# A change to a kernel

A Trainium2 kernel in raw Bass. Each change is traced through the code before it is run; then its result is given, and at the end why.

## The inputs

From the reference program:

~~~python
D_MODEL = 1024
BATCH = 1
SEQ = 1024
DEPTH = 1
DEC_BATCH = 1
DEC_SEQ = 512
PAST_LEN = 128
HEAD_DIM = 64
DIFF_HEADS = 4
DIFF_QK_DIM = HEAD_DIM
DIFF_V_DIM = 2 * HEAD_DIM
GQA_HEADS = 8
GQA_KV_HEADS = 2
GQA_GROUP = GQA_HEADS // GQA_KV_HEADS
DIFF_WIDTH = DIFF_HEADS * DIFF_V_DIM
GQA_WIDTH = GQA_HEADS * HEAD_DIM
MIX_WIDTH = DIFF_WIDTH + GQA_WIDTH
COL_SIZES = (DIFF_HEADS * 2 * DIFF_QK_DIM,
             DIFF_HEADS * 2 * DIFF_QK_DIM,
             DIFF_HEADS * DIFF_V_DIM,
             GQA_HEADS * HEAD_DIM,
             GQA_KV_HEADS * HEAD_DIM,
             GQA_KV_HEADS * HEAD_DIM)
IN_COLS = sum(COL_SIZES)
SPLITS = [int(v) for v in np.cumsum(COL_SIZES)[:-1]]
ROPE_THETA = 500000.0
PARTIAL_ROPE_DIM = HEAD_DIM // 4
AXIAL_THETA = 10000.0
GRID_W = 64
Q_BLOCK = 128
N_MEM = 256
XATTN_HEADS = 4
XATTN_HEAD_DIM = D_MODEL // XATTN_HEADS
D_FF = 2816
CONV_WIDTH = 3
EPS = 1e-6
kernel_name = "hybrid_diff_gqa2d_memxattn_convffn_encoder"
def setup_inputs(seed: int = 0) -> dict:
    key = jax.random.key(seed)
    ks = jax.random.split(key, 26)
    f32 = jnp.float32
    def nrm(k, shape, scale):
        return jax.random.normal(k, shape, f32) * scale
    def gain(k, shape):
        return 1.0 + 0.02 * jax.random.normal(k, shape, f32)
    L = DEPTH
    return {
        "x_prompt": nrm(ks[0], (BATCH, SEQ, D_MODEL), 1.0),
        "x_sample": nrm(ks[1], (DEC_BATCH, DEC_SEQ, D_MODEL), 1.0),
        "mem_prompt": nrm(ks[2], (BATCH, N_MEM, D_MODEL), 1.0),
        "mem_sample": nrm(ks[3], (DEC_BATCH, N_MEM, D_MODEL), 1.0),
        "norm_mix_g": gain(ks[4], (L, D_MODEL)),
        "w_in": nrm(ks[5], (L, D_MODEL, IN_COLS), D_MODEL ** -0.5),
        "lambda_q1": nrm(ks[6], (L, DIFF_QK_DIM), 0.1),
        "lambda_k1": nrm(ks[7], (L, DIFF_QK_DIM), 0.1),
        "lambda_q2": nrm(ks[8], (L, DIFF_QK_DIM), 0.1),
        "lambda_k2": nrm(ks[9], (L, DIFF_QK_DIM), 0.1),
        "diff_subln_g": gain(ks[10], (L, DIFF_V_DIM)),
        "gqa_q_norm_g": gain(ks[11], (L, HEAD_DIM)),
        "gqa_k_norm_g": gain(ks[12], (L, HEAD_DIM)),
        "w_out": nrm(ks[13], (L, MIX_WIDTH, D_MODEL), MIX_WIDTH ** -0.5),
        "norm_xattn_g": gain(ks[14], (L, D_MODEL)),
        "norm_mem_g": gain(ks[15], (L, D_MODEL)),
        "w_xq": nrm(ks[16], (L, D_MODEL, D_MODEL), D_MODEL ** -0.5),
        "w_xkv": nrm(ks[17], (L, D_MODEL, 2 * D_MODEL), D_MODEL ** -0.5),
        "w_xo": nrm(ks[18], (L, D_MODEL, D_MODEL), D_MODEL ** -0.5),
        "norm_ffn_g": gain(ks[19], (L, D_MODEL)),
        "w_up": nrm(ks[20], (L, D_MODEL, 2 * D_FF), D_MODEL ** -0.5),
        "conv_w": nrm(ks[21], (L, CONV_WIDTH, 2 * D_FF), 0.5),
        "conv_b": nrm(ks[22], (L, 2 * D_FF), 0.02),
        "w_down": nrm(ks[23], (L, D_FF, D_MODEL), D_FF ** -0.5),
        "final_norm_g": gain(ks[24], (D_MODEL,)),
    }
def setup_inputs(seed=0):
    import zlib
    import numpy as np
    out = dict(_drawn_inputs(seed))
    spreads = {}
    factors = {'norm_mix_g': 2.926,
     'lambda_q1': 3.896,
     'lambda_k2': 8.0,
     'diff_subln_g': 4.718,
     'gqa_q_norm_g': 8.0,
     'gqa_k_norm_g': 8.0,
     'norm_xattn_g': 8.0,
     'norm_mem_g': 8.0,
     'norm_ffn_g': 5.308,
     'conv_b': 4.883,
     'final_norm_g': 2.858}
    for name, (base, spread) in spreads.items():
        noise = np.random.default_rng([zlib.crc32(name.encode()), seed]).standard_normal(out[name].shape)
        drawn = base * np.exp(spread * noise) if base else spread * noise
        out[name] = __import__('jax').numpy.asarray(drawn.astype(out[name].dtype))
    for name, factor in factors.items():
        out[name] = (out[name] * factor).astype(out[name].dtype)
    return out
~~~

## The kernel

This version passes the check below. Parts that the changes do not touch are left out, as marked.

~~~python
import itertools
import math
from collections import deque, namedtuple
from contextlib import ExitStack
import numpy as np
import concourse.bass as bass
from concourse import mybir
F32 = mybir.dt.float32
F32R = mybir.dt.float32r
ALU = mybir.AluOpType
ACT = mybir.ActivationFunctionType
AX = mybir.AxisListType
# ... lines 13 to 26 left out
X_HEADS = 4
# ... lines 28 to 121 left out
        self.after = {}
# ... lines 123 to 125 left out
        self.after[kind, what] = (engine, [o for o in after if o])
# ... lines 127 to 178 left out
def plan(pairs, bounds):
# ... lines 180 to 223 left out
    for i in range(NU * NT):
# ... lines 225 to 251 left out
        late = [("key_out", (X_HEADS - 1, 1)), ("value_store", (X_HEADS - 1, 3)), ("value_store", (X_HEADS - 1, 2))] if i == NT else []
        put("POOL", done + (2.2 if diff else 0.8), 0.85 if diff else 0.6, "v_split", (i,), ("nat", (i,)), *late)
# ... lines 254 to 353 left out
    before = [p for p in pairs if p.unit == NU - 2][-1]
# ... lines 355 to 1155 left out
TPC = BANK // P
EB = X_HD // P
XU = X_HEADS * CH
KB = 1024
FLOOR = 17056
H_AT = [64 * KB, 96 * KB, 128 * KB]
SAMPLE = range(SEQS[0] // P, NT)
XO_TILES = [0, 1, 2, 3, 8, 9, 10, 11, 4, 5, 6, 7]
LAST = FT - 1
ST = len(SAMPLE)
PTILES = SEQS[0] // P
S_DOWNS, P_DOWNS = 2 * ST, 2 * PTILES
HK = KT // 2
PRODUCTS = ("w11", "s2", "s1", "w12", "s3", "w22", "s4")
PARTNER = {"w11": "h11", "s2": "t2", "s1": "t1", "w12": "h21", "s3": "t3", "w22": "t4", "s4": "h22"}
PRODUCT_BANK = {"w11": 2, "w12": 2, "s2": 3, "s3": 3, "s1": 0, "s4": 0, "w22": 1}
NP = len(PRODUCTS)
H_OPERANDS = {"h11": (64, 0), "h21": (72, 8), "h22": (80, 24), "t1": (16, 88), "t2": (96, 104), "t3": (112, 120), "t4": (128, 136)}
W_OPERANDS = {"w11": 184, "s2": 160, "s1": 180, "w22": 164, "w12": 168, "s4": 168, "s3": 188}
DOWN_SLOTS = (152, 192, 156)
EDGE = 3 * P
SAMPLE_WEAVE = {3: (0, 1), 4: (2, 3), 5: (4, 5), 6: (6,), 7: (7,)}
PAIRS = (FT - 2) // 2
SUMMED = FT + PAIRS
BLOCKS = ("s2", "s4", "s3", "s1")
DOWN_BLOCKS = ("t1", "t3", "t4", "t2")
DOWNS = ("p7", "p4", "p1", "p6", "p5", "p3", "p2")
ND, FIRST_DOWNS = len(DOWNS), 16
LEAVES = (2, 3, 0, 1)
PAIR_DOWNS = 4 * ND
OPENS = ("p7", "p1", "p2")
LEFT = {"p7": "s3", "p4": "a22", "p1": "a11", "p6": "s2", "p5": "s1", "p3": "s4", "p2": "a12"}
DOWN_WEIGHT = {"p7": "t3", "p4": "t4", "p1": "b11", "p6": "t2", "p5": "t1", "p3": "b22", "p2": "b21"}
LANDS = {"p7": (1, 1), "p4": (1, 0), "p1": (0, 0), "p6": (1, 0), "p5": (1, 1), "p3": (0, 1), "p2": (0, 0)}
S_ORDER = ("p7", "p1", "p4", "p6", "p5", "p2", "p3")
S_LEFT = [LEFT[p] for p in S_ORDER]
SUM_ORDER = ("s3", "s1", "s2", "s4")
S_SLOTS = (172, 176, 188)
S_PER = 2 * ND
S_REST = S_PER * PAIRS
S_ALL = S_REST + 2 * S_DOWNS
S_WEIGHTS = ND * PAIRS + 4
S_WEAVE = ({1: "p7", 3: "p1", 5: "p4", 7: "p6"}, {1: "p5", 3: "p2", 5: "p3"})
def operand_order():
# ... lines 1200 to 1207 stand in the diff
def slot_of(i, name):
    return "w11" if (i, name) == (LAST, "s4") else name
FIRST_SUMS, FIRST_LOWS, PER_TURN = 2, 7, 3
def operand_steps(i):
    first = PER_TURN * (i - FIRST_SUMS)
    if i < FIRST_SUMS:
        return range(0)
    if i < FIRST_LOWS:
        return range(first, 4 * HK if i == FIRST_LOWS - 1 else first + PER_TURN)
    first = 4 * HK + PER_TURN * (i - FIRST_LOWS)
    return range(first, min(first + PER_TURN, 4 * HK + HK * len(H_OPERANDS)))
BY_POOL = (0,)
END_BANKS = [4, 5, 6, 7, 2, 3, 1]
LATE_BLOCKS = 3
BLOCK_BEHIND = {0: ("m_load", (NT - 1,)), 1: ("m_load", (NT - 1,)), **{z: ("m_load", (NT + 1,)) for z in range(SUMMED - LATE_BLOCKS, SUMMED)}}
def rest_plan():
    still = {e: 0.0 for e in ("PE", "DVE", "ACT", "POOL", "SP")}
    steps = Plan({}, {**still, "DVE": 0.4}, still, {"PE": 0.4, "DVE": 0.1, "ACT": 0.1, "POOL": 0.12}, {})
    put = steps.put
    both = 2 * NT
    def unit_at(u):
        return 141 + 17.4 * u
    def tile_at(t):
        return 11.8 * t if t < NT else unit_at(XU - 1) + 6 + 11.8 * (t - NT)
    for k in range(2):
        put("SP", 0.1 + k, 0.5, "x_load", (k,))
    for t in range(both):
        xo, j = t >= NT, t % NT
        b = tile_at(t)
        if t >= 2:
            old = []
            if not xo:
                if t >= 4:
                    old = [("y_store", (t - 4,)), ("scale", (t - 4,))]
            else:
                old = [("y_store", (XO_TILES[j],))]
                old += [("y_store", (t - 3,)), ("scale", (t - 3,))] if j >= 3 else [("q", (XU - 1 if j == 2 else XU - 4, 1, 1))]
            put("SP", b - 18, 0.5, "x_load", (t,), *old)
        if t >= EARLY:
            old = []
            early = 20 if t == NT else 0
            if xo:
                room = ("q", (XU - 4 if j == 0 else XU - 1, 1, 1)) if j < 3 else ("acc", (t - 2, 3))
# ... lines 1251 to 1281 left out
        late = [("pv", (XU - 1, 1))] if t == NT + TPC else []
        put("ACT", done + 6.7, 1.0, "h_hi", (t,), ("norm_turn", (t,)), *late)
# ... lines 1284 to 1362 left out
def rest_phase(nc, block, a, key_scratch, value_scratch, mix_scratch, o_scratch, x1, x2, sums, x_rows, y_rows, ident, half,
# ... lines 1364 to 1366 left out
    with ExitStack() as ctx:
# ... lines 1368 to 1400 left out
        s_at = {"s3": 148 * KB, "a11": 150 * KB, "a22": 196 * KB, "s2": 198 * KB, "s1": 200 * KB, "a12": 202 * KB, "s4": TOP}
        b_hi, b_lo = [{n: sb(f"b_{n}_{z}", [P, HB], int(at + d), F32R) for n, at in s_at.items()} for z, d in (("hi", 0), ("lo", KB))]
        b_raw = {"a11": s_g[0][:, 0:HB], "a12": s_g[1][:, 0:HB], "a22": s_g[1][:, HB:BANK],
                 **{n: sb(f"b_{n}_raw", [P, HB], int(s_at[n] + KB))[:, :] for n in ("s3", "s2", "s1", "s4")}}
# ... lines 1405 to 1421 left out
        a_hi = {n: sb(f"a_{n}_hi", [P, BANK], int(at), F32R) for n, at in
                (("s3", -13 * KB), ("a22", -15 * KB), ("a11", -11 * KB), ("s2", -13 * KB), ("s1", -9 * KB), ("s4", -5 * KB), ("a12", -15 * KB))}
        a_at = {"s3": -11 * KB, "a22": TOP, "a11": 196 * KB, "s2": 198 * KB, "s1": -7 * KB, "s4": -3 * KB, "a12": 200 * KB}
        a_lo = {n: sb(f"a_{n}_lo", [P, BANK], int(at), F32R) for n, at in a_at.items()}
        halves = [[g[:, c * BANK:(c + 1) * BANK] for c in range(2)] for g in g_raw]
        a_raw = {"a11": halves[0][0], "s2": halves[0][1], "a12": halves[1][0], "a22": halves[1][1],
                 **{n: sb(f"a_{n}_raw", [P, BANK], int(a_at[n]))[:, :] for n in ("s3", "s1", "s4")}}
# ... lines 1429 to 1479 left out
        s_room, row_sum_done, row_mean, row_rstd, s_out = (sem(n) for n in ("s_room", "row_sum_done", "row_mean", "row_rstd", "s_out"))
# ... lines 1481 to 1495 left out
        scaled, out_a, out_b, y_sent = (sem(n) for n in ("scaled", "out_a", "out_b", "y_sent"))
        ready_at = {step: n + 1 for n, step in enumerate(operand_order())}
        down_at = {step: S_WEIGHTS + n for n, step in enumerate(down_order())}
        all_weights = S_WEIGHTS + len(down_at)
# ... lines 1500 to 1538 left out
        def _(sp):
# ... lines 1540 to 1659 left out
                    sp.dma_start(gain[:, :], a["norm_ffn_g"][0].partition_broadcast(P)).then_inc(gain_loaded, 16)
                elif kind == "up_load":
                    s, = what
                    if s == 0:
                        sp.wait_ge(recycled, 1)
                        sp.wait_ge(pv_done, EB * XU)
                    sp.dma_start(stage[s][:, :], a["w_up_units"][s * FT]).then_inc(stage_loaded[s], 16)
            def load(i, s):
                sp.wait_ge(w_split[s], i)
                sp.dma_start(stage[s][:, :], a["w_up_units"][i + s * FT]).then_inc(stage_loaded[s], 16)
            def load_s(m, p):
                n = s_weight(m, p)
                if n >= 3:
                    sp.wait_ge(s_down, 2 * (n - 2) if n <= ND * PAIRS + 2 else S_REST + ST)
                if m >= PAIRS:
                    src = a["w_down"][0][m * P:(m + 1) * P, p * BANK:(p + 1) * BANK]
                elif DOWN_WEIGHT[p] in DOWN_BLOCKS:
                    src = sums[FT + m][DOWN_BLOCKS.index(DOWN_WEIGHT[p])]
                else:
                    f, c = 2 * m + int(DOWN_WEIGHT[p][1]) - 1, int(DOWN_WEIGHT[p][2]) - 1
                    src = a["w_down"][0][f * P:(f + 1) * P, c * BANK:(c + 1) * BANK]
                sp.dma_start(sd_raw[n % 3][:, :], src).then_inc(wd_in[n % 3], 16)
            def load_operand(i, name):
                if i == 0 and name in ("s1", "w11"):
                    sp.wait_ge(w_split[0 if name == "s1" else 1], FT)
                elif i == 0 and name == "s3":
                    sp.wait_ge(s_down, S_REST + S_DOWNS)
                elif i == 0 and name != "s4":
                    sp.wait_ge(up_done, 2 * LAST + (1 if name == "s2" else 2))
                elif name == "s4":
                    sp.wait_ge(op_done, done_at(i, "w11" if i == LAST else "w12"))
                elif name == "w12":
                    sp.wait_ge(op_done, done_at(i - 1, "s4"))
                else:
                    sp.wait_ge(op_done, done_at(i - 1, name))
                if name in BLOCKS:
                    src = sums[i][BLOCKS.index(name)]
                else:
                    unit, cols = i + FT * (name[1] == "2"), slice(0, BANK) if name[2] == "1" else slice(BANK, D)
                    src = a["w_up_units"][unit][:, cols]
                sp.dma_start(wop_raw[slot_of(i, name)][:, :], src).then_inc(op_in[name], 16)
            def load_down(m, p):
                n = down_at[m, p]
                if n == S_WEIGHTS:
                    sp.wait_ge(up_done, 2 * LAST + 1)
                elif n < S_WEIGHTS + 3:
                    sp.wait_ge(y_sent, 16 * (n - S_WEIGHTS))
                else:
                    sp.wait_ge(pair_down, 4 * (n - S_WEIGHTS - 2))
                if m == FT - 2:
                    src = a["w_down"][0][m * P:(m + 1) * P, p * BANK:(p + 1) * BANK]
                elif DOWN_WEIGHT[p] in DOWN_BLOCKS:
                    src = sums[FT + m][DOWN_BLOCKS.index(DOWN_WEIGHT[p])]
                else:
                    f, c = 2 * m + int(DOWN_WEIGHT[p][1]) - 1, int(DOWN_WEIGHT[p][2]) - 1
                    src = a["w_down"][0][f * P:(f + 1) * P, c * BANK:(c + 1) * BANK]
                sp.dma_start(wd_raw[n % 3][:, :], src).then_inc(wd_in[n % 3], 16)
            def load_last(c):
                sp.wait_ge(op_done, done_at(LAST, "w11"))
                sp.dma_start(we_raw[c][:, :], a["w_down"][0][LAST * P:(LAST + 1) * P, c * BANK:(c + 1) * BANK]).then_inc(we_in, 16)
            def load_rows(t):
                sp.dma_start(x_p[:, t, :], x2[t * P:(t + 1) * P, :]).then_inc(rows_loaded, 16)
            def send_sample(t):
                sp.wait_ge(s_out, LEAVES.index(t) + 1)
                sp.dma_start(y_rows(SAMPLE[t]), x_s[t][:, :]).then_inc(*((y_sent, 16) if t < 2 else (s_room, 16)))
            load(1, 0)
            load(1, 1)
            sp.wait_ge(norm_turned, both)
            for s in range(3):
                sp.wait_ge(y_stored_xo[s], 16 * (NT // 3))
            for z in range(2):
                sp.wait_ge(block_out[z], 16 * 4 * (SUMMED // 2))
            for t in range(ST):
                sp.dma_start(x_s[t][:, :], x2[SAMPLE[t] * P:(SAMPLE[t] + 1) * P, :]).then_inc(rows_loaded, 16)
            load_s(0, "p7")
            load_s(0, "p1")
            load(2, 0)
            load_s(0, "p4")
            for i in range(1, FT):
                m = i // 2 - 1
                if i + 1 < FT:
                    load(i + 1, 1)
                if i == LAST:
                    load_s(FT - 2, 0)
                    load_s(FT - 2, 1)
                elif i % 2 == 0:
                    load_s(m, "p6")
                    load_s(m, "p5")
                elif i > 1:
                    load_s(m + 1, "p7")
                    load_s(m + 1, "p1")
                if i + 2 < FT:
                    load(i + 2, 0)
                if i % 2 == 0:
                    load_s(m, "p2")
                    load_s(m, "p3")
                elif 1 < i < LAST:
                    load_s(m + 1, "p4")
            load_operand(0, "s1")
            load_operand(0, "w11")
            load_s(FT - 1, 0)
            load_operand(0, "s2")
            load_s(FT - 1, 1)
            load_operand(0, "w22")
            load_operand(0, "w12")
            load_operand(0, "s3")
            sp.wait_ge(up_done, 2 * FT)
            sp.dma_start(gain_s[:, :], a["final_norm_g"].partition_broadcast(P)).then_inc(s_room, 16)
            for i in range(FT):
                more = i < LAST
                if more:
                    for name in ("w11", "s2", "s1"):
                        load_operand(i + 1, name)
                m, even = i // 2, i % 2 == 0
                load_operand(i, "s4")
                if i == LAST:
                    load_last(0)
                    load_last(1)
                    load_down(FT - 2, 0)
                    load_down(FT - 2, 1)
                elif even and i:
                    load_down(m - 1, DOWNS[3])
                elif i > 1:
                    load_down(m, DOWNS[0])
                elif i == 1:
                    for t in range(3):
                        load_rows(t)
                if more:
                    load_operand(i + 1, "s3")
                    if even and i:
                        load_down(m - 1, DOWNS[4])
                    elif i > 1:
                        load_down(m, DOWNS[1])
# ... lines 1793 to 1798 stand in the diff
                            load_rows(t)
                    if even and i:
                        load_down(m - 1, DOWNS[5])
                    load_operand(i + 1, "w12")
                    if i == 0:
                        send_sample(2)
# ... lines 1805 to 1813 stand in the diff
                        load_down(m, DOWNS[2])
            sp.wait_ge(op_done, done_at(LAST, "s2"))
            sp.dma_start(gain_p[:, :], a["final_norm_g"].partition_broadcast(P)).then_inc(last_gain, 16)
            for m, scaled_by, count in ((0, out_b, 1), *((m, out_a, m) for m in range(1, PTILES - 1))):
                sp.wait_ge(scaled_by, count)
                sp.dma_start(y_rows(m), x_p[:, m, :]).then_inc(y_sent, 16)
            for c in range(2):
                cols = slice(c * BANK, (c + 1) * BANK)
                sp.wait_ge(out_a, PTILES - 1 + c)
                sp.dma_start(y_rows(PTILES - 1)[:, cols], x_p[:, PTILES - 1, cols]).then_inc(y_sent, 16)
            sp.wait_ge(y_sent, 16 * (NT - 1))
            sp.wait_ge(s_room, 16 * 3)
        @block.gpsimd
        def _(pool):
            steps = 0
            for _, kind, what in order["POOL"]:
                if kind == "rstd":
                    t, = what
                    pool.wait_ge(mean_done, t + 1)
                    if t >= 2:
                        pool.wait_ge(normed_done, t - 1)
                    nc.gpsimd.tensor_tensor(stat[:, t % 2, 1:2], stat[:, t % 2, 0:1], half[:, 0:1], ALU.pow).then_inc(rstd_done, 1)
                elif kind == "wxq_split":
                    h, part = what
                    if h == 0 and part == 0:
                        pool.wait_ge(*done.merged)
                        for stored in done.stored:
                            pool.wait_ge(*stored)
                    pool.wait_ge(wxq_loaded[h % 2], 16 * (h // 2 + 1))
                    two = slice(2 * part, 2 * part + 2)
                    raw, hi = wxq_raw[h % 2][:, two, :], wxq_hi[h % 2][:, two, :]
                    nc.gpsimd.tensor_scalar(hi, raw, 1.0, 1.0, ALU.mult, ALU.mult).then_inc(pool_step, 1)
                    steps += 1
                    pool.wait_ge(pool_step, steps)
                    nc.gpsimd.tensor_tensor(wxq_lo[h % 2][:, two, :], raw, f32(hi), ALU.subtract).then_inc(wxq_split, 1)
                elif kind in ("k_split", "v_split"):
                    h, part = what
                    if kind == "k_split":
                        pool.wait_ge(k_loaded[h % 2], 16 * (h // 2 + 1))
                        hi, lo, raw = (z[h % 2][:, part, :] for z in (k_hi, k_lo, k_raw))
                    else:
                        pool.wait_ge(v_loaded[h % 2], 16 * (h // 2 + 1))
                        hi, lo, raw = (z[h % 2][:, 2 * part:2 * part + 2, :] for z in (v_hi, v_lo, v_raw))
# ... lines 1857 to 1885 left out
            def b_sums(m, name):
                if name == "s3" or name == "s1":
# ... lines 1888 to 1893 left out
                x, y, op = {"s3": (a11, a21, ALU.subtract), "s1": (a21, a22, ALU.add), "s2": (b_raw["s1"], a11, ALU.subtract),
                            "s4": (a12, b_raw["s2"], ALU.subtract)}[name]
                nc.gpsimd.tensor_tensor(b_raw[name], x, y, op).then_inc(a_sum, 1)
            def low(i, name):
                slot = slot_of(i, name)
                pool.wait_ge(op_hi, ready_at[name, i])
                nc.gpsimd.tensor_tensor(wop_lo[slot][:, :], wop_raw[slot][:, :], f32(wop_hi[slot][:, :]), ALU.subtract).then_inc(op_ready, 1)
            def a_sums(m, name):
# ... lines 1902 to 1904 left out
                elif name == "s1":
# ... lines 1906 to 1908 left out
                else:
                    pool.wait_ge(a_sum, sum_of(m, name) - 1)
                    if m and name == "s4":
                        pool.wait_ge(pair_down, pair_at(m - 1, "p3"))
                (a11, a21), (a12, a22) = halves
                x, y, op = {"s3": (a11, a21, ALU.subtract), "s1": (a21, a22, ALU.add), "s2": (a_raw["s1"], a11, ALU.subtract),
                            "s4": (a12, a_raw["s2"], ALU.subtract)}[name]
                nc.gpsimd.tensor_tensor(a_raw[name], x, y, op).then_inc(a_sum, 1)
            def sample_rstd(t):
                pool.wait_ge(row_mean, t + 2)
                two = last_stat[:, PTILES + LEAVES[t]:PTILES + LEAVES[t] + 2, 0:1]
                nc.gpsimd.tensor_tensor(two, two, half[:, 0:2].unsqueeze(2), ALU.pow).then_inc(row_rstd, 1)
# ... lines 1921 to 1929 left out
            for i in range(1, FT):
                m, even, more = i // 2 - 1, i % 2 == 0, i < LAST
                if even:
                    s_low(m, "p4")
                    for name in ("s1", "s2", "s4"):
                        b_sums(m, name)
                else:
                    if i > 1:
                        s_low(m, "p2")
                        s_low(m, "p3")
                    if more:
                        b_sums(m + 1, "s3")
                if more:
                    up_low(i + 1, 0)
                    for p in ("p6", "p5") if even else ("p7", "p1"):
                        s_low(m if even else m + 1, p)
                    up_low(i + 1, 1)
                else:
                    s_low(FT - 2, 0)
                    s_low(FT - 2, 1)
                    low(0, "w11")
                    low(0, "s1")
                    low(0, "s2")
                    s_low(FT - 1, 0)
                    s_low(FT - 1, 1)
            low(0, "s3")
            low(0, "w22")
            low(0, "w12")
            low(1, "w11")
            low(1, "s2")
            low(1, "s1")
            sample_rstd(0)
            low(0, "s4")
            low(1, "s3")
            low(1, "w22")
            for i in range(1, FT):
                m, even, more = i // 2, i % 2 == 0, i < LAST
                low(i, "w12")
                if i == 1:
                    sample_rstd(2)
                elif i == 2:
                    down_low(0, DOWNS[1])
                if even:
                    down_low(m - 1, DOWNS[2])
                elif i > 1:
# ... lines 1975 to 1980 stand in the diff
                    a_sums(m - 1, "s2")
# ... lines 1982 to 1988 stand in the diff
                    down_low(*((m - 1, DOWNS[3]) if even else (m, DOWNS[0])))
                    low(i + 1, "s3")
                    if i > 1:
                        down_low(*((m - 1, DOWNS[4]) if even else (m, DOWNS[1])))
                    low(i + 1, "w22")
                    if even:
                        down_low(m - 1, DOWNS[5])
            for c in range(2):
                down_low(FT - 2, c)
            for c in range(2):
                last_low(c)
            pool.wait_ge(last_gain, 16)
            def apply_gain(m):
                pool.wait_ge(scaled, BY_POOL.index(m) + 1)
                nc.gpsimd.tensor_tensor(x_p[:, m, :], x_p[:, m, :], gain_p[:, :], ALU.mult).then_inc(out_b, 1)
            for m in range(PTILES):
                pool.wait_ge(row_mean, ST + m + 1)
                nc.gpsimd.tensor_tensor(last_stat[:, m, 0:1], last_stat[:, m, 0:1], half[:, 0:1], ALU.pow).then_inc(row_rstd, 1)
                if m - 1 in BY_POOL:
                    apply_gain(m - 1)
        @block.tensor
        def _(pe):
            def sample_up(i, s, k):
                if k == 0:
                    pe.wait_ge(w_split[s], i + 1)
                    if i:
                        pe.wait_ge(s_conv_done, 2 * (i - 1) + s + 1)
                wh, wl = (w[s][:, k * P:(k + 1) * P] for w in (w_hi, w_lo))
                hh, hl = hs_hi[:, k, :], hs_lo[:, k, :]
                for j, (l, r) in enumerate(((wh, hh), (wh, hl), (wl, hh))):
                    ins = nc.tensor.matmul(one_bank(s), l, r, start=(k == 0 and j == 0), stop=(k == KT - 1 and j == 2))
                if k == KT - 1:
                    ins.then_inc(up_done, 1)
            for _, kind, what in order["PE"]:
                if kind == "acc":
                    t, part = what
                    if part == 0:
                        if t < EARLY:
                            pe.wait_ge(done.tiles, t + 1)
                        else:
                            pe.wait_ge(m_split, t - EARLY + 1)
                        if t == 0:
                            pe.wait_ge(*done.weights)
# ... lines 2032 to 2181 left out
            def product(i, name, k):
                if k == 0:
                    pe.wait_ge(op_ready, ready_at[name, i])
                    if name == "w11":
# ... lines 2186 to 2190 left out
                    elif name == "s1":
                        pe.wait_ge(*((c12_done, i) if i else (s_conv_done, 2 * LAST + 1)))
                    elif name == "w12":
# ... lines 2194 to 2196 left out
                    elif name == "w22":
                        pe.wait_ge(*((c21_done, i) if i else (s_conv_done, 2 * FT)))
                    elif name == "s4":
                        pe.wait_ge(c22_done, i + 1)
                mine, cols = slice(k * P, (k + 1) * P), slice(k * BANK, (k + 1) * BANK)
                opens = name in ("w11", "s2", "s1", "w22")
# ... lines 2203 to 2263 left out
        def _(act):
# ... lines 2265 to 2323 left out
            def high(i, name):
                slot = slot_of(i, name)
                act.wait_ge(op_in[name], 16 * (i + 1))
                nc.scalar.copy(wop_hi[slot][:, :], wop_raw[slot][:, :]).then_inc(op_hi, 1)
# ... lines 2328 to 2346 left out
            def a_high(m, name):
                if name in ("s3", "s2", "s1", "s4"):
# ... lines 2349 to 2368 left out
            for i in range(FT):
                m, even, more = i // 2 - 1, i % 2 == 0, i < LAST
                if even and i:
                    s_high(m, "p4")
                elif i == LAST:
                    s_high(m, "p2")
                    b_high(m, "a12")
                    b_high(m, "s4")
# ... lines 2377 to 2380 left out
                    high(0, "w11")
                    high(0, "s1")
                elif i > 1:
# ... lines 2384 to 2386 left out
                    b_high(m, "s4")
                sample_mid(i, 0)
                if more:
# ... lines 2390 to 2404 left out
                if even and i:
                    b_high(m, "s2")
                    b_high(m, "s1")
                    s_high(m, "p6")
                    s_high(m, "p5")
                elif i and more:
                    s_high(m + 1, "p7")
                    s_high(m + 1, "p1")
                elif i:
                    high(0, "s2")
                    s_high(LAST, 0)
                sample_mid(i, 1)
                if more:
# ... lines 2418 to 2424 left out
            def gate_first(i):
                act.wait_ge(op_done, done_at(i, "w12"))
                nc.scalar.copy(gate[:, first], one_bank(PRODUCT_BANK["w12"]))
                act.wait_ge(*((late_prod, i) if i else (s_down, S_ALL)))
                mid(i, 0, first, one_bank(PRODUCT_BANK["w12"]), c11_out)
            def value_whole(i):
                act.wait_ge(c22_done, i + 1)
                act.wait_ge(c21_done, i + 1)
                mid(i, 1, whole, value[:, :], value_mid)
# ... lines 2434 to 2436 left out
            def edge_high(i):
                act.wait_ge(edge_prod, i + 1)
                if i == LAST:
                    act.wait_ge(op_done, done_at(LAST, "w11"))
                    nc.scalar.copy(e_hi[:, edge], conv[:, 0, edge]).then_inc(part_hi, 1)
                else:
                    act.wait_ge(pair_down, pair_at(PAIRS - 1, "p6"))
                    nc.scalar.copy(f_hi[:, edge], g_raw[0][:, edge]).then_inc(part_hi, 1)
            def silu_late(i):
                act.wait_ge(late_conv, i + 1)
                nc.scalar.activation(conv[:, 0, rest], conv[:, 0, rest], ACT.Silu).then_inc(late_silu, 1)
            def late_high(i):
                act.wait_ge(late_prod, i + 1)
                hi, raw = (e_hi, conv[:, 0, :]) if i == LAST else (f_hi, g_raw[0])
                nc.scalar.copy(hi[:, rest], raw[:, rest]).then_inc(part_hi, 1)
            def sample_square(t):
                act.wait_ge(s_add, S_REST + S_DOWNS + ST + t + 1)
                if t != LEAVES[0]:
                    act.wait_ge(row_sum_done, LEAVES.index(t))
                nc.scalar.activation(junk_s[:, :], x_s[t][:, :], ACT.Square, scale=D ** -0.5,
                                     accum_out=last_stat[:, PTILES + t, 0:1]).then_inc(row_sum_done, 1)
            def w11_out(i):
                act.wait_ge(op_done, done_at(i, "w11"))
                act.wait_ge(*((value_conv, i) if i else (s_split, 2)))
                nc.scalar.copy(value[:, second], one_bank(PRODUCT_BANK["w11"])).then_inc(p1_out, 1)
            high(0, "s3")
            high(0, "w22")
            high(0, "w12")
            w11_out(0)
            high(1, "w11")
            high(1, "s2")
            sample_square(2)
            sample_square(3)
            high(1, "s1")
            gate_first(0)
            high(0, "s4")
            sample_square(0)
            sample_square(1)
            silu_edge(0)
            high(1, "s3")
            value_whole(0)
            high(1, "w22")
            for i in range(1, FT):
                m, even, more = i // 2, i % 2 == 0, i < LAST
                high(i, "w12")
                act.wait_ge(c12_done, i)
                mid(i - 1, 0, second, gate[:, second], late_mid)
# ... lines 2484 to 2489 stand in the diff
                    down_high(m - 1, DOWNS[6])
                if more:
# ... lines 2492 to 2513 stand in the diff
                    a_high(m - 1, "s4")
                    a_high(m - 1, "a12")
                elif more:
                    a_high(m, "s3")
                if more:
# ... lines 2519 to 2525 stand in the diff
                    down_high(m - 1, DOWNS[5])
            for c in range(2):
                down_high(FT - 2, c)
            for c in range(2):
                last_high(c)
            edge_high(LAST)
            act.wait_ge(c12_done, FT)
            mid(LAST, 0, second, gate[:, second], late_mid)
            silu_late(LAST)
            late_high(LAST)
            def by_rstd(m):
                act.wait_ge(row_rstd, 2 + m + 1)
                nc.scalar.mul(x_p[:, m, :], x_p[:, m, :], last_stat[:, m, 0:1]).then_inc(scaled, 1)
            for m in range(PTILES):
                for c in range(2):
                    cols = slice(c * BANK, (c + 1) * BANK)
                    act.wait_ge(end_add, 2 * m + c + 1)
                    if m:
                        act.wait_ge(row_sum_done, ST + 2 * m + c - 1)
                    nc.scalar.activation(junk_p[:, cols], x_p[:, m, cols], ACT.Square, scale=D ** -0.5,
                                         accum_out=last_stat[:, m, c:c + 1]).then_inc(row_sum_done, 1)
                if m - 1 in BY_POOL:
                    by_rstd(m - 1)
        @block.vector
        def _(dve):
            for _, kind, what in order["DVE"]:
                if kind == "m_lo":
                    t, = what
                    dve.wait_ge(m_hi_done, t - EARLY + 1)
                    hi, lo, raw = m_tiles(t)
                    nc.vector.tensor_tensor(lo, raw, f32(hi), ALU.subtract).then_inc(m_split, 1)
                elif kind == "y":
                    t, = what
                    slot, loaded, stored, turn = x_slot(t)
                    dve.wait_ge(acc_done, 4 * (t + 1))
                    dve.wait_ge(loaded, 16 * turn)
                    if t == 1:
                        nc.vector.tensor_tensor(slot[:, 0:BANK], half_acc(t, 0), slot[:, 0:BANK], ALU.add)
                        nc.vector.tensor_tensor(slot[:, BANK:D], half_acc(t, 1), slot[:, BANK:D], ALU.add).then_inc(y_done, 1)
                    else:
                        nc.vector.tensor_tensor(slot[:, :], acc(t), slot[:, :], ALU.add).then_inc(y_done, 1)
                elif kind == "mean":
# ... lines 2568 to 2637 left out
            def b_low(m, name):
                dve.wait_ge(a_rounded, s_at_step(m, name))
                if name in ("s1", "s2"):
                    dve.wait_ge(a_sum, s_sum_of(m, "s2" if name == "s1" else "s4"))
# ... lines 2642 to 2661 left out
            for i in range(FT):
# ... lines 2663 to 2670 left out
                if not even and i > 1:
                    b_low(m, "a12")
                    b_low(m, "s4")
# ... lines 2674 to 2681 left out
                if even and i:
# ... lines 2683 to 2688 left out
                    b_low(m, "s1")
# ... lines 2690 to 2711 left out
                if 2 <= i < FT - 2:
                    dve.wait_ge(a_sum, s_sum_of(m, "s2" if even else "s4"))
# ... lines 2714 to 2740 left out
            def a_low(m, name):
                dve.wait_ge(a_rounded, a_at_step(m, name))
                if name in ("a11", "s2"):
                    dve.wait_ge(a_sum, sum_of(m, "s2" if name == "a11" else "s4"))
# ... lines 2745 to 2756 left out
            def sample_scale(t):
                nc.vector.scalar_tensor_tensor(x_s[t][:, :], x_s[t][:, :], last_stat[:, PTILES + t, 0:1], gain_s[:, :], ALU.mult,
                                               ALU.mult).then_inc(s_out, 1)
            edge, rest = slice(0, EDGE), slice(EDGE, 2 * BANK)
            first, second = slice(0, BANK), slice(BANK, 2 * BANK)
            def add_s4(i):
                dve.wait_ge(op_done, done_at(i, "s4"))
                dve.wait_ge(v_done, i + 1)
                nc.vector.tensor_tensor(gate[:, second], one_bank(PRODUCT_BANK["s4"]), gate[:, second], ALU.add).then_inc(c12_done, 1)
# ... lines 2766 to 2769 left out
            def edge_shifts(i):
                dve.wait_ge(c11_out, i + 1)
                two_shifts(i, 0, (slice(1, BANK), slice(0, BANK - 1)), (slice(0, BANK - 1), slice(1, BANK)), edge_conv)
            def value_shifts(i):
                dve.wait_ge(value_mid, i + 1)
                two_shifts(i, 1, (slice(1, 2 * BANK), slice(0, 2 * BANK - 1)), (slice(0, 2 * BANK - 1), slice(1, 2 * BANK)), value_conv)
            def add_s2(i):
                dve.wait_ge(p1_out, i + 1)
                dve.wait_ge(op_done, done_at(i, "s2"))
                if i:
                    dve.wait_ge(late_conv, i)
                nc.vector.tensor_tensor(gate[:, second], one_bank(PRODUCT_BANK["s2"]), value[:, second], ALU.add).then_inc(v_done, 1)
            def add_s3_s1(i):
                dve.wait_ge(op_done, done_at(i, "s3"))
                if i:
                    dve.wait_ge(value_conv, i)
                nc.vector.tensor_tensor(value[:, first], one_bank(PRODUCT_BANK["s3"]), value[:, second], ALU.add).then_inc(u_done, 1)
                dve.wait_ge(u_done, i + 1)
                dve.wait_ge(v_done, i + 1)
                nc.vector.tensor_tensor(value[:, second], one_bank(PRODUCT_BANK["s1"]), value[:, first], ALU.add).then_inc(c22_done, 1)
            def subtract_w22(i):
                dve.wait_ge(op_done, done_at(i, "w22"))
                dve.wait_ge(c22_done, i + 1)
                nc.vector.tensor_tensor(value[:, first], value[:, first], one_bank(PRODUCT_BANK["w22"]), ALU.subtract).then_inc(c21_done, 1)
            def sample_mean(t):
                dve.wait_ge(row_sum_done, LEAVES.index(t) + 1)
                nc.vector.tensor_scalar(last_stat[:, PTILES + t, 0:1], last_stat[:, PTILES + t, 0:1], EPS, None, ALU.add).then_inc(row_mean, 1)
            for n in range(S_DOWNS):
                sample_add(LAST, n)
            add_s2(0)
            sample_mean(2)
            sample_mean(3)
            add_s3_s1(0)
            edge_shifts(0)
            subtract_w22(0)
            dve.wait_ge(s_room, 16)
            dve.wait_ge(row_rstd, 1)
            sample_scale(2)
            add_s4(0)
            value_shifts(0)
            gated(0, edge, edge_silu, edge_prod)
            sample_mean(0)
            sample_mean(1)
# ... lines 2813 to 2827 stand in the diff
                    gated_low(i - 1, rest, 2)
# ... lines 2829 to 2836 stand in the diff
                prompt_adds(i, 2)
                if even:
                    a_low(m - 1, "s2")
                elif 1 < i < LAST:
# ... lines 2841 to 2848 stand in the diff
                    prompt_add(PAIR_DOWNS * PAIRS - 4)
                    dve.wait_ge(value_mid, FT)
                    two_shifts(i, 1, (slice(1, EDGE), slice(0, EDGE - 1)), (slice(0, EDGE), slice(1, EDGE + 1)), value_conv)
                    prompt_add(PAIR_DOWNS * PAIRS - 3)
                    add_s4(i)
                else:
                    prompt_adds(i, 3)
                    if even:
                        a_low(m - 1, "s1")
                    value_shifts(i)
                prompt_adds(i, 4)
                gated(i, edge, edge_silu, edge_prod)
            gated_low(LAST, edge, 3)
            two_shifts(LAST, 1, (rest, slice(EDGE - 1, 2 * BANK - 1)), (slice(EDGE, 2 * BANK - 1), slice(EDGE + 1, 2 * BANK)), value_conv)
            late_shifts(LAST)
            def last_add(n):
                t, cols = n // 2, slice(n % 2 * BANK, (n % 2 + 1) * BANK)
                dve.wait_ge(end_down, n + 1)
                nc.vector.tensor_tensor(x_p[:, t, cols], one_bank(END_BANKS[n % len(END_BANKS)]), x_p[:, t, cols], ALU.add).then_inc(end_add, 1)
            last_add(0)
            dve.wait_ge(value_conv, FT + 1)
            gated(LAST, rest, late_silu, late_prod)
            last_add(1)
            gated_low(LAST, rest, 4)
            def mean(m):
                dve.wait_ge(row_sum_done, ST + 2 * m + 2)
                nc.vector.scalar_tensor_tensor(last_stat[:, m, 0:1], last_stat[:, m, 0:1], EPS, last_stat[:, m, 1:2],
                                               ALU.add, ALU.add).then_inc(row_mean, 1)
            half_cols = [slice(c * BANK, (c + 1) * BANK) for c in range(2)]
            def scale(m, cols=slice(0, D)):
                dve.wait_ge(row_rstd, 2 + m + 1)
                nc.vector.scalar_tensor_tensor(x_p[:, m, cols], x_p[:, m, cols], last_stat[:, m, 0:1], gain_p[:, cols], ALU.mult,
                                               ALU.mult).then_inc(out_a, 1)
            last_add(2)
            last_add(3)
            mean(0)
            last_add(4)
            last_add(5)
            mean(1)
            for n in range(6, 10):
                last_add(n)
            mean(2)
            mean(3)
# ... lines 2892 to 2985 left out
~~~

## The check

Each version is built for the chip and then run in the instruction-level simulator with its race detector on. The run must end, and the outputs must be finite and agree with the reference within bounds. A version can fail by a data race, a semaphore race, a deadlock, NaN or inf, wrong values, a read of memory that it has not written, or a refusal by the build. The simulator fills memory that was never written with NaN and refuses most reads of bytes that still belong to an earlier tile.

## Change 1, to the kernel above

~~~diff
--- before.py
+++ after.py
@@ -1200,8 +1200,9 @@
     out = [("w11", 0), ("s1", 0), ("s2", 0), ("s3", 0), ("w22", 0)]
     for i in range(FT):
         more = i < LAST
-        out += [("w12", i)] + ([("w11", i + 1), ("s2", i + 1), ("s1", i + 1)] if more else [])
-        out += [("s4", i)] + ([("s3", i + 1), ("w22", i + 1)] if more else [])
+        late = [("s4", i)] if i == 1 else []
+        out += [("w12", i)] + ([("w11", i + 1), *late, ("s2", i + 1), ("s1", i + 1)] if more else [])
+        out += ([] if late else [("s4", i)]) + ([("s3", i + 1), ("w22", i + 1)] if more else [])
     return out
 def down_order():
     return [(m, p) for m in range(PAIRS) for p in DOWNS] + [(FT - 2, 0), (FT - 2, 1)]
@@ -1793,6 +1794,9 @@
                     if i == 1:
                         for t in range(3, 6):
                             load_rows(t)
+                    if i == 1:
+                        send_sample(0)
+                        send_sample(1)
                     load_operand(i + 1, "w22")
                     if i == 1:
                         for t in range(6, PTILES):
@@ -1805,9 +1809,7 @@
                         send_sample(3)
                         load_down(0, DOWNS[0])
                     if i == 1:
-                        send_sample(0)
                         load_down(0, DOWNS[1])
-                        send_sample(1)
                     if even and i:
                         load_down(m - 1, DOWNS[6])
                     elif i:
@@ -1975,6 +1977,8 @@
                     down_low(m - 1, DOWNS[6])
                 if more:
                     low(i + 1, "w11")
+                    if i == 1:
+                        low(i, "s4")
                     low(i + 1, "s2")
                 if even:
                     a_sums(m - 1, "s1")
@@ -1982,7 +1986,8 @@
                     a_sums(m - 1, "s4")
                 if more:
                     low(i + 1, "s1")
-                low(i, "s4")
+                if i != 1:
+                    low(i, "s4")
                 if more:
                     if not even:
                         a_sums(m, "s3")
@@ -2484,6 +2489,8 @@
                 w11_out(i)
                 if i == 2:
                     down_high(0, DOWNS[1])
+                if i <= 2:
+                    silu_late(i - 1)
                 if even:
                     down_high(m - 1, DOWNS[2])
                 elif i > 1:
@@ -2492,22 +2499,31 @@
                     high(i + 1, "w11")
                 else:
                     edge_high(LAST - 1)
-                silu_late(i - 1)
+                if i > 2:
+                    silu_late(i - 1)
+                if i == 1:
+                    high(i, "s4")
                 if more:
                     high(i + 1, "s2")
                 if even:
                     a_high(m - 1, "a22")
                 if more:
+                    if i == 1:
+                        gate_first(i)
                     high(i + 1, "s1")
                 else:
                     late_high(LAST - 1)
-                gate_first(i)
+                if i > 1:
+                    gate_first(i)
                 if even:
                     a_high(m - 1, "a11")
                     a_high(m - 1, "s2")
-                high(i, "s4")
+                if i > 1:
+                    high(i, "s4")
                 if more:
                     down_high(*((m - 1, DOWNS[3]) if even else (m, DOWNS[0])))
+                if i == 1:
+                    value_whole(i)
                 silu_edge(i)
                 if even:
                     a_high(m - 1, "s1")
@@ -2519,7 +2535,8 @@
                     high(i + 1, "s3")
                     if i > 1:
                         down_high(*((m - 1, DOWNS[4]) if even else (m, DOWNS[1])))
-                value_whole(i)
+                if i > 1:
+                    value_whole(i)
                 if more:
                     high(i + 1, "w22")
                 if even:
@@ -2813,15 +2830,17 @@
             sample_scale(3)
             for i in range(1, FT):
                 m, even, more = i // 2, i % 2 == 0, i < LAST
-                if i > 1:
+                if i > 2:
                     add_s4(i - 1)
-                if i == 2:
-                    sample_scale(1)
                 if i == LAST:
                     gated_low(i - 1, edge, 1)
                 late_shifts(i - 1)
                 add_s2(i)
                 gated(i - 1, rest, late_silu, late_prod)
+                if i == 1:
+                    dve.wait_ge(row_rstd, 2)
+                    sample_scale(0)
+                    sample_scale(1)
                 if i > 1:
                     a_low(m - 1, "a22" if even else "s4")
                 if i == LAST:
@@ -2829,8 +2848,8 @@
                 elif i == 2:
                     dve.wait_ge(rows_loaded, 16 * (ST + PTILES))
                 prompt_adds(i, 0)
-                edge_shifts(i)
                 if i > 1:
+                    edge_shifts(i)
                     a_low(m - 1, "a11" if even else "a12")
                 prompt_adds(i, 1)
                 add_s3_s1(i)
@@ -2841,8 +2860,8 @@
                     a_low(m, "s3")
                 subtract_w22(i)
                 if i == 1:
-                    dve.wait_ge(row_rstd, 2)
-                    sample_scale(0)
+                    edge_shifts(i)
+                    add_s4(i)
                     value_shifts(i)
                     a_low(0, "s3")
                 elif i == LAST:
~~~

### Trace

1. Hunks in order.
 - `operand_order`: for i = 1, ("s4", 1) moves to just after ("w11", 2). This shifts `ready_at`, so the values on `op_hi` and `op_ready`.
 - SP, i = 1: `send_sample(0)` and `send_sample(1)` move before `load_operand(2, "w22")`, touching `x_s`, `s_out`, `y_sent`.
 - SP tail of i = 1: the two sends leave both sides of `load_down(0, DOWNS[1])`, touching `y_sent` and `wd_raw[1]`.
 - Pool: `low(1, "s4")` moves after `low(2, "w11")`.
 - ACT: `silu_late` moves earlier for i = 1 and 2; at i = 1 `high(1, "s4")`, `gate_first(1)` and `value_whole(1)` move earlier.
 - DVE: `add_s4(1)` moves from i = 2 into i = 1; `sample_scale(0)` and `(1)` move after `gated(0, rest)`; `edge_shifts(1)` moves after `subtract_w22(1)`.

2. Operand order. The list for i = 1 is now w12(1), w11(2), s4(1), s2(2), s1(2), s3(2), w22(2). At i = 1 ACT runs `high` on w12(1), w11(2), s4(1), s2(2), s1(2), s3(2), w22(2). Pool runs `low` in the same sequence. `low` waits `op_hi` at `ready_at[name, i]` and then increments `op_ready`, so the nth increment still belongs to the nth entry on both counters. At i = 2 and later the list has its old form, and ACT and Pool take `if i > 1` and `if i != 1`, which agree with it. The counts match.

3. Does the earlier s4 rounding starve on SP? SP at i = 1 loads w11(2), s2(2), s1(2), then s4(1). The s1(2) load waits for product s1(1), which waits `c12_done` of 1 from `add_s4(0)`, ahead of the loop. The s4 load waits `done_at(1, "w12")`; that product needs op_ready for w12(1), whose load is issued at i = 0, and its bank 2 is read out by `w11_out(1)`, which precedes `high(1, "s4")` on ACT. Some PE waits for w12 are left out. No printed edge points back to s4(1).

4. Does the new DVE order close a cycle with ACT at i = 1? DVE: `late_shifts(0)`, `add_s2(1)`, `gated(0, rest)`, scales, `add_s3_s1(1)`, `subtract_w22(1)`, `edge_shifts(1)`, `add_s4(1)`, `value_shifts(1)`.
 - `gated(0, rest)` takes `late_silu`, from `silu_late(0)`, which waits `late_conv` 1. `late_shifts(0)` gives that first.
 - `edge_shifts(1)` waits `c11_out` 2, from `gate_first(1)`, which waits `late_prod` 1. That comes from `gated(0, rest)`.
 - `value_whole(1)` waits `c22_done` 2 and `c21_done` 2, both given before `edge_shifts(1)` is reached.
 - `silu_edge(1)` follows `value_whole(1)` on ACT and needs the edge convolution, already possible then.
 - `add_s4(1)` waits for product s4(1), which waits `c22_done` 2 and op_ready.
 All close without a loop.

5. Does `add_s4(1)` disturb `gate[:, second]`? It waits `v_done` 2, the write of that region by `add_s2(1)`; that write waited `late_conv` 1, after the earlier gate contents were consumed. At i = 2 ACT waits `c12_done` 2 before `mid(1, 0, second, ...)`. The skipped `add_s4(i - 1)` at i = 2 leaves exactly one increment per i.

6. The sample scales. `dve.wait_ge(row_rstd, 2)` needs Pool `sample_rstd(2)`, called at i = 1 after `low(1, "w12")`; it waits `row_mean` 4, given by `sample_mean(0)` and `(1)` ahead of the loop. Order of scales is 2, 3, 0, 1, so `s_out` 3 and 4 mean tiles 0 and 1, as `LEAVES` says. SP holds the w22(2) load until both scales are done; they come before `add_s3_s1(1)`, so nothing they need follows w22(2).

7. Do both sends now share `y_sent` in flight? `send_sample(t)` for t < 2 ends in `y_sent, 16`. Before the change SP issued send 0, then `load_down(0, DOWNS[1])`, then send 1. In `load_down`, `down_at` for (0, DOWNS[1]) is S_WEIGHTS + 1, so the branch `sp.wait_ge(y_sent, 16 * (n - S_WEIGHTS))` waits 16. Only send 0 had been issued, so 16 meant send 0 exactly.

8. After the change SP issues send 0 (waits `s_out` 3), send 1 (waits `s_out` 4), load w22(2), two load_rows, load w12(2), then `load_down(0, DOWNS[1])` with `y_sent >= 16`. Up to 32 counts are now outstanding when a wait for 16 is made.

9. Does something between order the sends? The intervening waits are on `op_done` only: w22(1) and s4(1) finished. Neither product depends on `y_sent`. No `y_sent` wait stands between the two sends either. Queue order does not help: the Trainium skill's DMA page says completion is not FIFO per issuing engine, and that with two DMAs in flight on one semaphore a wait can pass before the earlier one has landed, since the later one's engine completions fill the count.

10. The consequence: the wait for 16 can be met by increments of send 1, or a mixture. The load then writes `wd_raw[1]`, whose reuse this wait guards; the evident purpose is to free a sample tile's room, though the addresses of `x_s` and `wd_raw` are in left-out lines. The ambiguity stands whatever the addresses: different increments can satisfy one wait.

11. The next load, (0, DOWNS[2]), waits 32, the total of both, so it is sound. The later `y_sent` wait of 16 * (NT - 1) is also a full total. `s_room` is safe: the gain load gives 16 before DVE scales tile 2, and send 2 needs that scale.

12. Weighing: counters, bank hand-offs and dependencies close in steps 2 to 6. The one fault is structural, independent of timing: the `y_sent >= 16` wait with two unordered DMAs on it. The race detector should name it as a semaphore race; a data race on the reused room is second, and less certain because the addresses are not printed. Forecast: failure by semaphore race.

Verdict before the run: it fails with a semaphore race (chance of passing: 9 in 100).

### Result

The version failed with a semaphore race.

~~~text
SemaphoreRace: SP (I-15357) waits for semaphore $253 r_y_sent >= 16, which can be met by SP (I-15347) (incremented it to 16) and also by SP (I-15349) (incremented it to 32): on hardware the wait may pass after either.
~~~

## Trying a fix

Steps 8 to 10 found it: `r_y_sent >= 16` is the wait of `load_down(0, DOWNS[1])`, and the increments to 16 and 32 are `send_sample(0)` and `send_sample(1)`. With both now issued first, the wait must count both completions.

~~~diff
--- before.py
+++ after.py
@@ -1705,5 +1705,5 @@
                     sp.wait_ge(up_done, 2 * LAST + 1)
                 elif n < S_WEIGHTS + 3:
-                    sp.wait_ge(y_sent, 16 * (n - S_WEIGHTS))
+                    sp.wait_ge(y_sent, 16 * 2)
                 else:
                     sp.wait_ge(pair_down, 4 * (n - S_WEIGHTS - 2))
~~~

Both loads that take this branch now wait for 32, the whole count of the two sends issued ahead of them. The later `y_sent` increments are issued after that wait, so none is ambiguous. No deadlock follows: both scales precede the sends and need neither down weight. The final total stays 11 times 16. A fault of the other moved lines may still be hidden, since several waits are in left-out code, but the printed orders close. Chance of passing: 84 in 100.

The patched version passed the check.

The pass confirms that a wait for the total of both sends removes the race, and that the moved lines hid no second fault that this check finds; the patched version was not run on a chip. The patch cures the fault and keeps the whole change. It gives up an overlap: the load of `(0, DOWNS[1])` now waits for send 1 as well as send 0. No other printed `y_sent` wait needs mending.

## Why change 1 failed

The rule comes from the message and from the Trainium skill's DMA page: DMAs in flight together on one semaphore can fill each other's count. A later increment is safe if it is ordered after the wait or after the increments that the wait counts. Before the change `send_sample(1)` stood behind the wait on SP, which protected it.

On a chip the load into `wd_raw` could start while send 0 still reads its tile. Whether the two share bytes rests on addresses left out, so actual damage is unclear.

The trace in hindsight. Steps 7 to 9 decided it, and the run bore out the verdict.

Steps 1 and 10 name the wrong slot: with `FT` = 2816 / 128 = 22, `PAIRS` is 10 and `S_WEIGHTS` is 74, so `n` is 75 and `wd_raw[n % 3]` is `wd_raw[0]`, not `wd_raw[1]`; the verdict does not rest on it.

Step 4 rests partly on left-out lines (`silu_edge`, the PE waits of w11 and w12), and step 10 on unprinted addresses. The patched version's pass settles the doubts about deadlock and operand order in the simulator; it does not settle whether the tiles overlap.

To carry over. When a change moves a DMA ahead of a wait on the semaphore it increments, recount which DMAs can be in flight at that wait: a wait for less than the total of those issued is ambiguous unless the DMAs that it does not count are ordered after the completion of those that it counts, as DMAs on one queue need not complete in order.
